# Transformer trunk: SSD and attention mixer, two FFNs, convolution module

A Trainium2 kernel in Tile, and a series of changes to it. Each change is traced through the code, then its result is given.

The kernel runs 256 tokens of width 1024 through a mixer of state-space and attention heads, an FFN, a convolution module and a second FFN, with a normalization at each `boundary`. `Flow` streams the weights as [128, 2048] chunks through 3 `wr` slots, and `split` turns each into a high part on ScalarE and a low part on VectorE, kept in 5 `wh` and 5 `wl` slots. `mm3` forms each product from three matmuls in PSUM. Side work is written as generators that `tick` advances between matmuls, with flags in `flow.ready` to order them. Tile slots and data dependencies order the engines, and `manual_schedule` keeps the PE in code order.

## The inputs

The reference program's inputs, by name, type and shape:

~~~text
x: float32 [1, 256, 1024]
mix_w_in: float32 [1, 1024, 3080]
ssd_conv_w: float32 [1, 4, 1024]
ssd_conv_b: float32 [1, 1024]
ssd_dt_bias: float32 [1, 8]
ssd_a_log: float32 [1, 8]
ssd_d: float32 [1, 8]
ssd_norm_w: float32 [1, 512]
mix_w_out: float32 [1, 1024, 1024]
conv_w_pw1: float32 [1, 1024, 2048]
conv_b_pw1: float32 [1, 2048]
conv_dw_w: float32 [1, 31, 1024]
conv_dw_b: float32 [1, 1024]
conv_ln_g: float32 [1, 1024]
conv_ln_b: float32 [1, 1024]
conv_w_pw2: float32 [1, 1024, 1024]
conv_b_pw2: float32 [1, 1024]
ffn_w_gate: float32 [2, 1024, 2816]
ffn_w_up: float32 [2, 1024, 2816]
ffn_w_down: float32 [2, 2816, 1024]
ln_mix_g: float32 [2, 1024]
ln_mix_b: float32 [2, 1024]
ln_ffn_g: float32 [2, 1024]
ln_ffn_b: float32 [2, 1024]
~~~

## The kernel

This version passes the check below.

~~~python
from contextlib import ExitStack
import numpy as np
import concourse.bass as bass
import concourse.tile as tile
from concourse import mybir
from concourse.masks import make_identity
from concourse._compat import with_exitstack
F32 = mybir.dt.float32
F32R = mybir.dt.float32r
AF = mybir.ActivationFunctionType
ALU = mybir.AluOpType
AX = mybir.AxisListType
PSUM = bass.MemoryType.PSUM
P = 128
S = 256
D = 1024
KT = D // P
HID = 2816
NJ = HID // P
CONF = 31
PAD = CONF - 1
ALPHA = 4.0 ** 0.25
EPS = 1e-5
NEG = -1e30
C_CW, C_CB, C_BPW, C_DW, C_DB, C_LG, C_LB, C_WDT = 0, 32, 40, 56, 304, 312, 320, 328
NPRM = 392
R_SSD, NSSD, R_LN, R_BP2 = 0, 536, 536, 536 + 8 * 1024
N_IN, N_OUT, N_FFN, N_PW1, N_PW2 = 12, 4, 33, 8, 4
NCHUNK = N_IN + N_OUT + 2 * N_FFN + N_PW1 + N_PW2
RING = 5
NX = 3
PE_T = [6, 6, 6, 7, 7, 8, 8, 10]
POOL_T = [11, 11, 11, 11, 11, 10, 10, 8]
class Flow:
    def __init__(self, nc, pool, w):
        self.nc, self.pool, self.w = nc, pool, w
        self.raw, self.parts = [], []
        self.steps = 0
        self.pieces = [4, 2, 2] + [2] * (NCHUNK - 3)
        self.todo = [(i, c) for i, n in enumerate(self.pieces) for c in range(n)]
        self.pos = 0
        self.done = 0
        self.tasks = []
        self.n = 0
        self.hold = False
        self.ready = set()
    def load(self, c=None):
        i = len(self.raw) if c is None or c == 0 else len(self.raw) - 1
        if i >= NCHUNK:
            return
        if i == len(self.raw):
            self.raw.append(self.pool.tile([P, 2048], F32, name=f"wr{i}", tag="wr", bufs=3))
        if c is None:
            self.nc.sync.dma_start(self.raw[i], self.w[i])
        else:
            n = 2048 // self.pieces[i]
            self.nc.sync.dma_start(self.raw[i][:, c * n:(c + 1) * n],
                                   self.w[i][:, c * n:(c + 1) * n])
    def split(self):
        nc = self.nc
        i, c = self.todo[self.steps]
        self.steps += 1
        if c == 0:
            while len(self.raw) < min(i + 3, NCHUNK):
                self.load()
            self.parts.append(
                (self.pool.tile([P, 2048], F32R, name=f"wh{i}", tag="wh", bufs=RING),
                 self.pool.tile([P, 2048], F32R, name=f"wl{i}", tag="wl", bufs=RING)))
        n = 2048 // self.pieces[i]
        sl = slice(c * n, (c + 1) * n)
        hi, lo = self.parts[i]
        nc.scalar.activation(hi[:, sl], self.raw[i][:, sl], AF.Copy)
        nc.vector.tensor_sub(lo[:, sl], self.raw[i][:, sl], hi[:, sl])
    def may_split(self):
        return self.steps < len(self.todo) and self.todo[self.steps][0] < self.done + RING
    def next(self):
        i = self.pos
        self.pos += 1
        while self.steps < len(self.todo) and self.todo[self.steps][0] <= i:
            self.split()
        return self.parts[i]
    def free(self, n=1):
        self.done += n
    def add(self, gen, delay=0):
        self.tasks.append([gen, delay])
    def step(self):
        for t in list(self.tasks):
            if t[1] > 0:
                t[1] -= 1
                continue
            try:
                next(t[0])
            except StopIteration:
                self.tasks.remove(t)
    def tick(self):
        self.n += 1
        if not self.hold and self.may_split():
            self.split()
        self.step()
    def drain(self):
        while self.tasks:
            self.step()
    def until(self, *names):
        while not set(names) <= self.ready:
            self.step()
@with_exitstack
def trunk(ctx: ExitStack, tc: tile.TileContext, w, prm, rows, x, xt, out):
    nc = tc.nc
    act, vec, pe, pool = nc.scalar, nc.vector, nc.tensor, nc.gpsimd
    cp = ctx.enter_context(tc.tile_pool(name="cp", bufs=1))
    wp = ctx.enter_context(tc.tile_pool(name="wp", bufs=1))
    pacc = ctx.enter_context(tc.tile_pool(name="pacc", bufs=4, space=PSUM))
    pgu = ctx.enter_context(tc.tile_pool(name="pgu", bufs=2, space=PSUM))
    pms = ctx.enter_context(tc.tile_pool(name="pms", bufs=2, space=PSUM))
    ctx.enter_context(tc.manual_schedule(engines={mybir.EngineType.PE}))
    flow = Flow(nc, wp, w)
    tick = flow.tick
    def acc_bank(name):
        return pacc.tile([P, 512], F32, name=name, tag="acc")
    def acc4(n):
        return [[acc_bank(f"{n}{t}{f}") for f in range(2)] for t in range(2)]
    def misc(name):
        return pms.tile([P, 512], F32, name=name, tag="misc")
    def gu(name):
        return pgu.tile([P, 512], F32, name=name, tag="gu")
    def mm3(o, lh, ll, rh, rl, start, stop):
        pe.matmul(o, lh, rh, start=start, stop=False)
        pe.matmul(o, lh, rl, start=False, stop=False)
        pe.matmul(o, ll, rh, start=False, stop=stop)
    def half(t):
        return slice(t * P, (t + 1) * P)
    def cols(f):
        return slice(f * 512, (f + 1) * 512)
    xh = cp.tile([P, KT, S], F32R, name="xh")
    xl = cp.tile([P, KT, S], F32R, name="xl")
    xtok = cp.tile([P, 2, D], F32, name="xtok")
    prmt = cp.tile([P, NPRM], F32, name="prmt")
    ident = cp.tile([P, P], F32, name="ident")
    make_identity(nc, ident)
    mhalf = cp.tile([P, 4], F32, name="mhalf")
    pool.memset(mhalf, -0.5)
    def rsqrt(dst, src, scale, n):
        t = cp.tile([P, n], F32, name="rs", tag=f"rs{n}", bufs=4)
        if scale == 1.0:
            pool.tensor_scalar(t, src, EPS, None, op0=ALU.add)
        else:
            pool.tensor_scalar(t, src, scale, EPS, op0=ALU.mult, op1=ALU.add)
        pool.tensor_tensor(dst, t, mhalf[:, :n], ALU.pow)
    def ln_rows(i):
        t = cp.tile([P, 2, D], F32, name=f"gb{i}", tag="lngb")
        nc.sync.dma_start(t, rows[R_LN + i * 2 * D:R_LN + (i + 1) * 2 * D]
                          .rearrange("(a d) -> a d", a=2).partition_broadcast(P))
        return t
    class Norm:
        def __init__(self, n, acc, gb, alpha):
            self.n, self.acc, self.gb, self.alpha = n, acc, gb, alpha
            self.st = [cp.tile([P, 2, 6], F32, name=f"st{n}{t}", tag=f"st{t}") for t in range(2)]
            self.mv = [cp.tile([P, 2], F32, name=f"mv{n}{t}", tag=f"mv{t}") for t in range(2)]
            self.rstd = [cp.tile([P, 1], F32, name=f"rd{n}{t}", tag=f"rd{t}") for t in range(2)]
        def sum(self, t, f):
            r = xtok[:, t, cols(f)]
            if self.alpha == 1.0:
                vec.tensor_add(r, self.acc[t][f], r)
            else:
                vec.scalar_tensor_tensor(r, r, self.alpha, self.acc[t][f],
                                         op0=ALU.mult, op1=ALU.add)
            vec.bn_stats(self.st[t][:, f, :], r)
        def stat(self, t):
            vec.bn_aggr(self.mv[t], self.st[t])
            rsqrt(self.rstd[t], self.mv[t][:, 1:2], 1.0, 1)
            for f in range(2):
                r = xtok[:, t, cols(f)]
                vec.scalar_tensor_tensor(r, r, self.mv[t][:, 0:1], self.gb[:, 0, cols(f)],
                                         op0=ALU.subtract, op1=ALU.mult)
        def fin(self, t, f):
            r = xtok[:, t, cols(f)]
            vec.scalar_tensor_tensor(r, r, self.rstd[t], self.gb[:, 1, cols(f)],
                                     op0=ALU.mult, op1=ALU.add)
        def flip(self, t, f):
            ps = misc(f"lt{self.n}{t}{f}")
            for i in range(4):
                pe.transpose(ps[:, half(i)], xtok[:, t, half(4 * f + i)], ident)
            src = ps.rearrange("p (i t) -> p i t", i=4)
            hi, lo = [v[:, 4 * f:4 * f + 4, half(t)] for v in (xh, xl)]
            act.activation(hi, src, AF.Copy)
            return lambda: vec.tensor_sub(lo, src, hi)
    def boundary(n, tail, acc, gb, head, alpha=ALPHA):
        nm = Norm(n, acc, gb, alpha)
        while flow.may_split():
            flow.split()
        flow.hold = True
        tail(0, 0, (0, 1))
        nm.sum(0, 0)
        tail(0, 1, (0, 1))
        nm.sum(0, 1)
        nm.stat(0)
        tail(1, 0, (0, 1))
        nm.fin(0, 0)
        nm.fin(0, 1)
        if head is None:
            for f in range(2):
                nc.sync.dma_start(out[0, half(0), cols(f)], xtok[:, 0, cols(f)])
            nm.sum(1, 0)
            tail(1, 1, (0, 1))
            nm.sum(1, 1)
            nm.stat(1)
            for f in range(2):
                nm.fin(1, f)
                nc.sync.dma_start(out[0, half(1), cols(f)], xtok[:, 1, cols(f)])
            return
        tail(1, 1, (0,))
        lo0 = nm.flip(0, 0)
        nm.sum(1, 0)
        tail(1, 1, (1,))
        flow.free(2)
        lo1 = nm.flip(0, 1)
        lo0()
        lo1()
        nm.sum(1, 1)
        nm.stat(1)
        nm.fin(1, 0)
        nm.fin(1, 1)
        def middle():
            flow.hold = False
            l0 = nm.flip(1, 0)
            l1 = nm.flip(1, 1)
            l0()
            l1()
        head(middle)
    def wstat(name):
        hi, lo = flow.next()
        o = gu(name).rearrange("p (c t) -> p c t", c=2)
        for c in range(2):
            for k in range(KT):
                sl = slice(k * 256 + c * P, k * 256 + (c + 1) * P)
                mm3(o[:, c, :], hi[:, sl], lo[:, sl], xh[:, k, :], xl[:, k, :],
                    k == 0, k == KT - 1)
                if k % 4 == 3:
                    if c == 1 and k == KT - 1:
                        flow.free()
                    tick()
        return o
    def by_halves(name, evac):
        def head(middle):
            ch = [flow.next() for _ in range(NX)]
            for t in range(2):
                banks = [gu(f"{name}{t}{b}") for b in range(2)]
                for i, (hi, lo) in enumerate(ch):
                    o = banks[i % 2][:, (i // 2) * 256:(i // 2) * 256 + 256]
                    for k in range(KT):
                        sl = slice(k * 256, (k + 1) * 256)
                        mm3(o, xh[:, k, half(t)], xl[:, k, half(t)], hi[:, sl], lo[:, sl],
                            k == 0, k == KT - 1)
                        if k == 3:
                            tick()
                    if t == 1:
                        flow.free()
                    flow.add(evac(i, t, o))
                    tick()
                if t == 0:
                    middle()
        return head
    def xstat_out(acc, lh, ll, ks):
        for n, kk in enumerate(ks[:-2]):
            hi, lo = flow.next()
            for j, k in enumerate(kk):
                for t in range(2):
                    for f in range(2):
                        sl = slice(j * 1024 + f * 512, j * 1024 + f * 512 + 512)
                        mm3(acc[t][f], lh[k][:, half(t)], ll[k][:, half(t)], hi[:, sl], lo[:, sl],
                            n == 0 and j == 0, False)
                    if j == 1 and t == 1:
                        flow.free()
                    tick()
        ch = [flow.next() for _ in range(2)]
        def tail(t, f, parts):
            for n in parts:
                hi, lo = ch[n]
                for j, k in enumerate(ks[n - 2]):
                    sl = slice(j * 1024 + f * 512, j * 1024 + f * 512 + 512)
                    mm3(acc[t][f], lh[k][:, half(t)], ll[k][:, half(t)], hi[:, sl], lo[:, sl],
                        False, n == 1 and j == 1)
                tick()
        return tail
    class Ffn:
        def __init__(self, n):
            self.n, self.h = n, {}
        def head(self, scope, middle):
            self.st, self.fp = scope
            by_halves(f"fh{self.n}", self.evac)(middle)
        def tiles(self, j):
            self.h[j] = tuple(self.fp.tile([P, S], F32R, name=f"{a}{self.n}_{j}", tag=a, bufs=7)
                              for a in ("hh", "hl"))
            return self.h[j]
        def evac(self, i, t, o):
            if t == 0:
                self.tiles(i)
            hh, hl = self.h[i]
            sg = self.fp.tile([P, P], F32, name="sgt", tag="sgt", bufs=3)
            act.activation(sg, o[:, :P], AF.Silu)
            vec.tensor_mul(sg, sg, o[:, P:])
            yield
            ps = misc(f"ht{i}{t}")
            pe.transpose(ps[:, :P], sg, ident)
            act.activation(hh[:, half(t)], ps[:, :P], AF.Copy)
            vec.tensor_sub(hl[:, half(t)], ps[:, :P], hh[:, half(t)])
        def side(self, j, o):
            hh, hl = self.tiles(j)
            sg = self.fp.tile([P, S], F32, name="sg", tag="sg", bufs=3)
            h = self.fp.tile([P, S], F32, name="h", tag="h", bufs=3)
            act.activation(sg, o[:, 0, :], AF.Silu)
            yield
            vec.tensor_mul(h, sg, o[:, 1, :])
            act.activation(hh, h, AF.Copy)
            vec.tensor_sub(hl, h, hh)
        def run(self):
            nd = NJ // 2
            acc = None
            for j in range(NX, NJ):
                o = wstat(f"f{self.n}_{j}")
                flow.add(self.side(j, o))
                if j % 2 == 1 and j < NJ - 1:
                    d = (j - 3) // 2
                    if acc is None:
                        acc = acc4(f"fa{self.n}")
                    hi, lo = flow.next()
                    for i in range(2):
                        hh, hl = self.h[2 * d + i]
                        for t in range(2):
                            for f in range(2):
                                sl = slice(i * 1024 + f * 512, i * 1024 + f * 512 + 512)
                                mm3(acc[t][f], hh[:, half(t)], hl[:, half(t)],
                                    hi[:, sl], lo[:, sl], d == 0 and i == 0, False)
                            if i == 1 and t == 1:
                                flow.free()
                            tick()
            flow.drain()
            ch = [flow.next() for _ in range(2)]
            def tail(t, f, parts):
                for n in parts:
                    hi, lo = ch[n]
                    for i in range(2):
                        hh, hl = self.h[2 * (nd - 2 + n) + i]
                        sl = slice(i * 1024 + f * 512, i * 1024 + f * 512 + 512)
                        mm3(acc[t][f], hh[:, half(t)], hl[:, half(t)], hi[:, sl], lo[:, sl],
                            False, n == 1 and i == 1)
                    tick()
            return acc, tail
    l0 = ExitStack()
    lp = l0.enter_context(tc.tile_pool(name="l0", bufs=1))
    def tk(name, dt=F32):
        return lp.tile([P, S], dt, name=name, tag="tk", bufs=16)
    xtr = wp.tile([P, KT, S], F32, name="xtr", tag="wr", bufs=3)
    wdt = lp.tile([P, 64], F32, name="wdt")
    rowt = lp.tile([P, NSSD], F32, name="rowt")
    nc.sync.dma_start(wdt, prm[:, C_WDT:C_WDT + 64])
    xt3 = xt.rearrange("(k p) t -> p k t", p=P)
    pdt = misc("pdt")
    def dt_mm(t, k):
        pe.matmul(pdt[:, t * 8:t * 8 + 8], xtr[:, k, half(t)], wdt[:, 8 * k:8 * k + 8],
                  start=k == 0, stop=k == KT - 1)
    for c in range(4):
        ks = slice(2 * c, 2 * c + 2)
        nc.sync.dma_start(xtr[:, ks, :], xt3[:, ks, :])
        if c:
            flow.load(c - 1)
        act.activation(xh[:, ks, :], xtr[:, ks, :], AF.Copy)
        vec.tensor_sub(xl[:, ks, :], xtr[:, ks, :], xh[:, ks, :])
        for k in range(2 * c, 2 * c + 2):
            dt_mm(0, k)
    flow.load(3)
    flow.load(0)
    nc.sync.dma_start(prmt, prm)
    flow.load(1)
    nc.sync.dma_start(rowt, rows[R_SSD:R_SSD + NSSD].partition_broadcast(P))
    dtb, alog, dsk, nw = rowt[:, 0:8], rowt[:, 8:16], rowt[:, 16:24], rowt[:, 24:536]
    tri = lp.tile([P, 384], F32, name="tri")
    pool.memset(tri, 1.0)
    for c in (0, 256):
        pool.affine_select(tri[:, c:c + P], tri[:, c:c + P], pattern=[[1, P]],
                           compare_op=ALU.is_ge, fill=0.0, base=0, channel_multiplier=-1)
    dist = lp.tile([P, 384], F32, name="dist")
    for c, b in ((0, 0), (128, -128), (256, 0)):
        pool.iota(dist[:, c:c + P], pattern=[[1, P]], base=b, channel_multiplier=-1,
                  allow_small_or_imprecise_dtypes=True)
        if c != 128:
            pool.affine_select(dist[:, c:c + P], dist[:, c:c + P], pattern=[[-1, P]],
                               compare_op=ALU.is_ge, fill=NEG, base=0, channel_multiplier=1)
    sel32 = lp.tile([8, 8], F32, name="sel32")
    pool.memset(sel32, 0.0)
    pool.affine_select(sel32, sel32, pattern=[[1, 8]], compare_op=ALU.not_equal,
                       fill=1.0, base=0, channel_multiplier=-1)
    sel = lp.tile([8, 8], F32R, name="sel")
    pool.tensor_copy(sel, sel32)
    qs = lp.tile([P, 4], F32, name="qs")
    for h in range(8):
        pool.memset(qs[(h % 2) * 64:(h % 2) * 64 + 64, h // 2:h // 2 + 1], 0.125 * 2.0 ** (h + 1))
    xbc, ready = {}, flow.ready
    def conv4(o, tiles):
        a = [lp.tile([P, S], F32, name=f"ca{c}", tag="ca", bufs=4) for c in tiles]
        cw = [prmt[:, C_CW + 4 * c:C_CW + 4 * c + 4] for c in tiles]
        for i, c in enumerate(tiles):
            act.activation(a[i], o[:, i, :], AF.Identity, scale=cw[i][:, 3:4],
                           bias=prmt[:, C_CB + c:C_CB + c + 1])
        yield
        for s in (1, 2, 3):
            for i in range(2):
                vec.scalar_tensor_tensor(a[i][:, s:], o[:, i, :S - s], cw[i][:, 3 - s:4 - s],
                                         a[i][:, s:], op0=ALU.mult, op1=ALU.add)
            if s == 2:
                yield
        yield
        for i, c in enumerate(tiles):
            xbc[c] = tk(f"xbc{c}")
            act.activation(xbc[c], a[i], AF.Silu)
            ready.add(c)
    u, dt, e, rr, r2, ser, nadt = [lp.tile([P, 2, 8], F32, name=n) for n in
                                   ("u", "dt", "e", "rr", "r2", "ser", "nadt")]
    aexp = lp.tile([P, 8], F32, name="aexp")
    acs = lp.tile([P, 16], F32, name="acs")
    cth = lp.tile([8, S], F32R, name="cth")
    ctl = lp.tile([8, S], F32R, name="ctl")
    cbm = lp.tile([P, 2, 384], F32, name="cbm")
    xdt = lp.tile([P, 2, 8, 64], F32, name="xdt")
    xsd = lp.tile([P, 2, 8, 64], F32, name="xsd")
    ys = [xsd[:, t].rearrange("p h d -> p (h d)") for t in range(2)]
    tri0, ones = tri[:, 0:P], tri[:, P:2 * P]
    def ssd():
        for k in range(KT):
            dt_mm(1, k)
        yield
        vec.tensor_add(u, pdt[:, :16].rearrange("p (t h) -> p t h", t=2),
                       dtb[:, None, :].to_broadcast([P, 2, 8]))
        vec.tensor_scalar(e, u, -1.0, None, op0=ALU.mult)
        vec.tensor_tensor(e, e, u, ALU.min)
        while not {4, 5, 6, 7} <= ready:
            yield
        for g in range(2):
            pcb = misc(f"pcb{g}")
            pe.matmul(pcb[:, 0:256], xbc[4 + g][:, 0:P], xbc[6 + g], start=True, stop=True)
            pe.matmul(pcb[:, 256:384], xbc[4 + g][:, P:], xbc[6 + g][:, P:], start=True, stop=True)
            vec.tensor_mul(cbm[:, g, :], pcb[:, :384], tri)
            yield
        while not {0, 1, 2, 3} <= ready:
            yield
        act.activation(e, e, AF.Exp)
        act.activation(aexp, alog, AF.Exp)
        yield
        vec.tensor_scalar(rr, e, 2.0, None, op0=ALU.add)
        vec.reciprocal(rr, rr)
        vec.tensor_mul(rr, rr, e)
        vec.tensor_mul(r2, rr, rr)
        yield
        vec.tensor_scalar(ser, r2, 2.0 / 17, None, op0=ALU.mult)
        for m in (15, 13, 11, 9):
            vec.scalar_tensor_tensor(ser, ser, 2.0 / m, r2, op0=ALU.add, op1=ALU.mult)
        yield
        for m in (7, 5, 3):
            vec.scalar_tensor_tensor(ser, ser, 2.0 / m, r2, op0=ALU.add, op1=ALU.mult)
        vec.scalar_tensor_tensor(ser, ser, 2.0, rr, op0=ALU.add, op1=ALU.mult)
        vec.scalar_tensor_tensor(dt, u, 0.0, ser, op0=ALU.max, op1=ALU.add)
        vec.tensor_mul(nadt, dt, aexp[:, None, :].to_broadcast([P, 2, 8]))
        yield
        pcs = misc("pcs")
        pe.matmul(pcs[:, 0:8], tri0, nadt[:, 0, :], start=True, stop=True)
        pe.matmul(pcs[:, 8:16], ones, nadt[:, 0, :], start=True, stop=False)
        pe.matmul(pcs[:, 8:16], tri0, nadt[:, 1, :], start=False, stop=True)
        vec.tensor_scalar(acs, pcs[:, :16], -1.0, None, op0=ALU.mult)
        pct = misc("pct")
        pe.matmul(pct[:8, 0:P], nadt[:, 0, :], tri0, start=True, stop=True)
        pe.matmul(pct[:8, P:S], nadt[:, 0, :], ones, start=True, stop=False)
        pe.matmul(pct[:8, P:S], nadt[:, 1, :], tri0, start=False, stop=True)
        act.activation(cth, pct[:8, :S], AF.Copy)
        vec.tensor_sub(ctl, pct[:8, :S], cth)
        yield
        for t in range(2):
            px = misc(f"px{t}")
            for c in range(4):
                pe.transpose(px[:, half(c)], xbc[c][:, half(t)], ident)
            px3 = px.rearrange("p (h d) -> p h d", h=8)
            vec.tensor_mul(xdt[:, t], px3, dt[:, t, :][:, :, None].to_broadcast([P, 8, 64]))
            vec.tensor_mul(xsd[:, t], px3, dsk[:, :, None].to_broadcast([P, 8, 64]))
            yield
        py = [acc_bank(f"py{t}") for t in range(2)]
        ems = {}
        def decay(h):
            pb = misc(f"pb{h}")
            sl = sel[:, h:h + 1].to_broadcast([8, P])
            pe.matmul(pb[:, :S], sl, cth, start=True, stop=False)
            pe.matmul(pb[:, :S], sl, ctl, start=False, stop=True)
            em = lp.tile([P, 384], F32, name=f"em{h}", tag="em", bufs=3)
            act.activation(em[:, 0:256], pb[:, 0:256], AF.Relu, bias=acs[:, h:h + 1])
            act.activation(em[:, 256:384], pb[:, P:256], AF.Relu, bias=acs[:, 8 + h:9 + h])
            act.activation(em, em, AF.Exp, scale=-1.0)
            vec.tensor_mul(em, em, cbm[:, h // 4, :])
            ems[h] = em
        def apply(h):
            em = ems.pop(h)
            hs = slice(h * 64, h * 64 + 64)
            pe.matmul(py[0][:, hs], em[:, 0:P], xdt[:, 0, h, :], start=True, stop=True)
            pe.matmul(py[1][:, hs], em[:, P:256], xdt[:, 0, h, :], start=True, stop=False)
            pe.matmul(py[1][:, hs], em[:, 256:384], xdt[:, 1, h, :], start=False, stop=True)
        for h in range(8):
            decay(h)
            if h:
                apply(h - 1)
            yield
        yield
        apply(7)
        yield
        for t in range(2):
            vec.tensor_add(ys[t], py[t], ys[t])
        ready.add("y")
    qk = {}
    def qk_evac(o, n, scaled):
        for c in range(2):
            qk[n + c] = tk(f"qk{n + c}")
            act.activation(qk[n + c], o[:, c, :], AF.Copy,
                           scale=qs[:, n + c:n + c + 1] if scaled else 1.0)
        ready.add(f"qk{n}")
        yield
    def xstat_in(n):
        ch = [flow.next() for _ in range(2)]
        o = []
        for t in range(2):
            o.append(gu(f"{n}{t}"))
            for k in range(KT):
                hi, lo = ch[k // 4]
                sl = slice((k % 4) * 512, (k % 4) * 512 + 512)
                mm3(o[t], xh[:, k, half(t)], xl[:, k, half(t)], hi[:, sl], lo[:, sl],
                    k == 0, k == KT - 1)
                if t == 1 and k % 4 == 3:
                    flow.free()
                if k % 2 == 1:
                    tick()
            yield o[t]
    v = lp.tile([P, 2, 512], F32, name="v")
    sm = lp.tile([P, 8, 2], F32, name="sm")
    mx = lp.tile([P, 8, 2], F32, name="mx")
    mh, ml = {}, {}
    pts = {}
    def softmax(hs):
        scs = {}
        def scores(h):
            b, c = (h % 2) * 64, h // 2
            ps = misc(f"ps{h}")
            pe.matmul(ps[:, 0:P], qk[c][b:b + 64, 0:P], qk[4 + c][b:b + 64, 0:P],
                      start=True, stop=True)
            pe.matmul(ps[:, P:384], qk[c][b:b + 64, P:], qk[4 + c][b:b + 64, :],
                      start=True, stop=True)
            sc = lp.tile([P, 384], F32, name=f"sc{h}", tag="sc", bufs=3)
            for t, sl in ((0, slice(0, P)), (1, slice(P, 384))):
                vec.tensor_tensor_reduce(sc[:, sl], ps[:, sl], dist[:, sl], -(2.0 ** -(h + 1)),
                                         3e38, ALU.add, ALU.min, mx[:, h, t:t + 1])
                act.activation(sc[:, sl], sc[:, sl], AF.Exp, scale=-1.0, bias=mx[:, h, t:t + 1],
                               accum_out=sm[:, h, t:t + 1])
            scs[h] = sc
        def flip(h):
            pt = misc(f"pt{h}")
            for i in range(3):
                pe.transpose(pt[:, half(i)], scs[h][:, half(i)], ident)
            pts[h] = lp.tile([P, 384], F32, name=f"pts{h}", tag="pts", bufs=4)
            act.activation(pts[h], pt[:, :384], AF.Copy)
        for h in hs:
            scores(h)
            yield
            if h > hs[0]:
                flip(h - 1)
                yield
        yield
        flip(hs[-1])
        ready.add(f"p{hs[-1]}")
    def attend(hs):
        po = gu(f"po{hs[0]}").rearrange("p (t d) -> p t d", t=2)
        for h in hs:
            o = slice((h % 4) * 64, (h % 4) * 64 + 64)
            vs = slice(h * 64, h * 64 + 64)
            pe.matmul(po[:, 0, o], pts[h][:, 0:P], v[:, 0, vs], start=True, stop=True)
            pe.matmul(po[:, 1, o], pts[h][:, P:256], v[:, 0, vs], start=True, stop=False)
            pe.matmul(po[:, 1, o], pts[h][:, 256:384], v[:, 1, vs], start=False, stop=True)
        rs = lp.tile([P, 4, 2], F32, name=f"rs{hs[0]}", tag="rsm", bufs=2)
        vec.reciprocal(rs, sm[:, hs[0]:hs[0] + 4, :])
        at = lp.tile([P, 2, 256], F32, name=f"at{hs[0]}", tag="at", bufs=1)
        for t in range(2):
            vec.tensor_mul(at[:, t].rearrange("p (h d) -> p h d", h=4),
                           po[:, t].rearrange("p (h d) -> p h d", h=4),
                           rs[:, :, t][:, :, None].to_broadcast([P, 4, 64]))
        yield
        for c in range(2):
            to_k(hs[0] // 2 + c, [at[:, t, half(c)] for t in range(2)])
            yield
    def to_k(k, srcs):
        pt = misc(f"mt{k}")
        for t in range(2):
            pe.transpose(pt[:, half(t)], srcs[t], ident)
        mh[k], ml[k] = tk(f"mh{k}", F32R), tk(f"ml{k}", F32R)
        act.activation(mh[k], pt[:, :S], AF.Copy)
        vec.tensor_sub(ml[k], pt[:, :S], mh[k])
    ss = lp.tile([P, 2, 2], F32, name="ss")
    rg = lp.tile([P, 2, 2], F32, name="rg")
    def gated(t, pz):
        y = ys[t]
        zs = lp.tile([P, 512], F32, name=f"zs{t}", tag="zs", bufs=1)
        act.activation(zs, pz, AF.Silu)
        vec.tensor_mul(y, y, zs)
        ready.add(f"z{t}")
        yield
        for g in range(2):
            sq = lp.tile([P, S], F32, name=f"sq{t}{g}", tag="ca", bufs=4)
            act.activation(sq, y[:, g * 256:(g + 1) * 256], AF.Square,
                           accum_out=ss[:, t, g:g + 1])
        rsqrt(rg[:, t, :], ss[:, t, :], 1.0 / 256, 2)
        yield
        for g in range(2):
            sl = slice(g * 256, (g + 1) * 256)
            vec.scalar_tensor_tensor(y[:, sl], y[:, sl], rg[:, t, g:g + 1], nw[:, sl],
                                     op0=ALU.mult, op1=ALU.mult)
        if t == 1:
            yield
            while "p7" not in ready:
                yield
            for c in range(4):
                to_k(4 + c, [ys[t][:, half(c)] for t in range(2)])
                if c % 2:
                    yield
    for n, tiles in enumerate(((4, 5), (6, 7), (0, 1), (2, 3))):
        o = wstat(f"xbc{tiles[0]}")
        flow.add(conv4(o, tiles))
        if n == 0:
            flow.add(ssd(), 1)
    for t, o in enumerate(xstat_in("v")):
        act.activation(v[:, t, :], o, AF.Copy)
    for n, (name, c) in enumerate((("q", 0), ("k", 4), ("q", 2), ("k", 6))):
        o = wstat(f"{name}{c}")
        flow.add(qk_evac(o, c, name == "q"))
        if n == 1:
            flow.add(softmax(range(0, 4)), 1)
    nc.sync.dma_start(xtok, x[0].rearrange("(t p) d -> p t d", p=P))
    gb = ln_rows(0)
    flow.until("p3", "qk6", "y")
    flow.add(attend(range(0, 4)))
    flow.step()
    flow.add(softmax(range(4, 8)), 1)
    for t, o in enumerate(xstat_in("z")):
        flow.add(gated(t, o))
    flow.until("p7", "z1")
    flow.add(attend(range(4, 8)))
    flow.step()
    flow.step()
    acc = acc4("op")
    tail = xstat_out(acc, mh, ml, [(0, 1), (2, 3), (4, 5), (6, 7)])
    flow.drain()
    dg, dgn = [None], sum(PE_T)
    def to_ffn0():
        l0.close()
        dgp = ctx.enter_context(tc.tile_pool(name="dg", bufs=1))
        dg[0] = dgp.tile([P, dgn, P], F32, name="dg")
        return scope("f0")
    def scope(name):
        st = ExitStack()
        return st, st.enter_context(tc.tile_pool(name=name, bufs=1))
    dw = prmt[:, C_DW:C_DW + 8 * CONF].rearrange("p (c k) -> p c k", c=8)
    def diagonals():
        n = 0
        for c in range(8):
            for k in range(PE_T[c]):
                act.activation(dg[0][:, n, :], ident, AF.Copy, scale=dw[:, c, k:k + 1])
                n += 1
                yield
                yield
    f0 = Ffn(0)
    boundary(0, tail, acc, gb, lambda m: f0.head(to_ffn0(), m))
    flow.add(diagonals(), 4)
    gb = ln_rows(1)
    acc, tail = f0.run()
    co = []
    def to_conv():
        f0.st.close()
        co.append(ctx.enter_context(tc.tile_pool(name="co", bufs=1)))
        return scope("ci")
    class Conv:
        def head(self, middle):
            self.st, self.p = to_conv()
            self.zt = co[0].tile([P, 2, D], F32, name="zt")
            self.bp2 = co[0].tile([P, D], F32, name="bp2")
            nc.sync.dma_start(self.bp2, rows[R_BP2:R_BP2 + D].partition_broadcast(P))
            self.st4 = co[0].tile([P, 2, 4, 6], F32, name="st4")
            self.pt = {}
            self.live = []
            by_halves("pwh", self.evac)(middle)
        def evac(self, c, t, o):
            xc = self.p.tile([P, 256], F32, name=f"xc{c}{t}", tag="xc", bufs=3)
            act.activation(xc, o, AF.Copy)
            yield
            if t == 0:
                self.pt[c] = acc_bank(f"pt{c}").rearrange("p (c t) -> p c t", c=2)
            for i in range(2):
                pe.transpose(self.pt[c][:, i, half(t)], xc[:, half(i)], ident)
            if t == 1:
                self.glu(c, self.pt.pop(c))
        def glu(self, c, o):
            if c > 3:
                flow.until(f"add{c - 4}")
            sg = self.p.tile([P, S], F32, name=f"sg{c}", tag="sg", bufs=2)
            act.activation(sg, o[:, 1, :], AF.Sigmoid, bias=prmt[:, C_BPW + 8 + c:C_BPW + 9 + c])
            hp = self.p.tile([P, PAD + S], F32, name=f"hp{c}", tag="hp", bufs=4)
            vec.memset(hp[:, :PAD], 0.0)
            vec.scalar_tensor_tensor(hp[:, PAD:], o[:, 0, :], prmt[:, C_BPW + c:C_BPW + c + 1], sg,
                                     op0=ALU.add, op1=ALU.mult)
            self.live.append(c)
            flow.add(self.taps_pe(c, hp), 1)
            flow.add(self.taps_pool(c, hp), 1)
        def taps_pe(self, c, hp):
            while c > 3 and f"add{c - 4}" not in flow.ready:
                yield
            pc = acc_bank(f"pc{c}")[:, :S]
            n0, n = sum(PE_T[:c]), PE_T[c]
            for k in range(n):
                pe.matmul(pc, dg[0][:, n0 + k, :], hp[:, k:k + S], start=k == 0, stop=k == n - 1)
                if k % 2 == 1:
                    yield
            flow.add(self.taps_dve(c, hp, pc))
        def taps_dve(self, c, hp, pc):
            for k in range(PE_T[c], CONF - POOL_T[c]):
                vec.scalar_tensor_tensor(pc, hp[:, k:k + S], dw[:, c, k:k + 1], pc,
                                         op0=ALU.mult, op1=ALU.add)
                if (k - PE_T[c]) % 2 == 1:
                    yield
            while f"pool{c}" not in flow.ready:
                yield
            yield
            a = self.p.tile([P, S], F32, name=f"hc{c}", tag="hc", bufs=2)
            vec.tensor_add(a, pc, self.ap[c])
            flow.ready.add(f"add{c}")
            yield
            ps = misc(f"ct{c}")
            for t in range(2):
                pe.transpose(ps[:, half(t)], a[:, half(t)], ident)
            act.activation(self.zt[:, :, half(c)], ps[:, :S].rearrange("p (t c) -> p t c", t=2),
                           AF.Copy)
            flow.ready.add(f"zt{c}")
            if c % 2 == 1:
                while f"zt{c - 1}" not in flow.ready:
                    yield
                for t in range(2):
                    vec.bn_stats(self.st4[:, t, c // 2, :],
                                 self.zt[:, t, (c - 1) * P:(c + 1) * P])
                flow.ready.add(f"st{c}")
        ap = {}
        def taps_pool(self, c, hp):
            while c > 2 and f"add{c - 3}" not in flow.ready:
                yield
            ap = self.ap[c] = self.p.tile([P, S], F32, name=f"ap{c}", tag="ap", bufs=3)
            for k in range(CONF - POOL_T[c], CONF):
                if k == CONF - POOL_T[c]:
                    act.activation(ap, hp[:, k:k + S], AF.Identity, scale=dw[:, c, k:k + 1],
                                   bias=prmt[:, C_DB + c:C_DB + c + 1])
                else:
                    pr = self.p.tile([P, S], F32, name=f"pr{c}{k}", tag="pr", bufs=4)
                    act.activation(pr, hp[:, k:k + S], AF.Copy, scale=dw[:, c, k:k + 1])
                    pool.tensor_tensor(ap, ap, pr, ALU.add)
                yield
            flow.ready.add(f"pool{c}")
        def run(self):
            for c in range(NX, 8):
                self.glu(c, wstat(f"pw{c}"))
            flow.until("st1", "st3", "st5", "st7")
            self.st.close()
            self.st, p = scope("cl")
            zt = self.zt
            mv = p.tile([P, 2, 2], F32, name="cmv")
            rstd = p.tile([P, 2], F32, name="crs")
            for t in range(2):
                vec.bn_aggr(mv[:, t, :], self.st4[:, t])
            rsqrt(rstd, mv[:, :, 1], 1.0, 2)
            mh, ml = {}, {}
            for f in range(2):
                for t in range(2):
                    z = zt[:, t, cols(f)]
                    vec.tensor_scalar(z, z, mv[:, t, 0:1], rstd[:, t:t + 1],
                                      op0=ALU.subtract, op1=ALU.mult)
            for c in range(8):
                ps = misc(f"cb{c}")
                for t in range(2):
                    pe.transpose(ps[:, half(t)], zt[:, t, half(c)], ident)
                sw = p.tile([P, S], F32, name=f"sw{c}", tag="sw", bufs=3)
                mh[c] = p.tile([P, S], F32R, name=f"ch{c}")
                ml[c] = p.tile([P, S], F32R, name=f"cl{c}")
                act.activation(sw, ps[:, :S], AF.Silu, scale=prmt[:, C_LG + c:C_LG + c + 1],
                               bias=prmt[:, C_LB + c:C_LB + c + 1])
                vec.tensor_copy(mh[c], sw)
                vec.tensor_sub(ml[c], sw, mh[c])
            def residual():
                yield
                for t in range(2):
                    vec.scalar_tensor_tensor(xtok[:, t, :], xtok[:, t, :], ALPHA, self.bp2,
                                             op0=ALU.mult, op1=ALU.add)
                    yield
            flow.add(residual())
            acc = acc4("p2")
            tail = xstat_out(acc, mh, ml, [(0, 1), (2, 3), (4, 5), (6, 7)])
            flow.drain()
            return acc, tail
    cv = Conv()
    boundary(1, tail, acc, gb, cv.head)
    gb = ln_rows(2)
    acc, tail = cv.run()
    def to_ffn1():
        cv.st.close()
        return scope("f1")
    f1 = Ffn(1)
    boundary(2, tail, acc, gb, lambda m: f1.head(to_ffn1(), m), alpha=1.0)
    gb = ln_rows(3)
    acc, tail = f1.run()
    boundary(3, tail, acc, gb, None)
    f1.st.close()
def _chunks(i):
    w_in, w_out = i['mix_w_in'][0], i['mix_w_out'][0]
    def ws(*blocks):
        c = np.concatenate([b.reshape(KT, P, 1, P) for b in blocks], axis=2)
        return c.transpose(1, 0, 2, 3).reshape(P, 2048)
    def cols(m, c):
        return m[:, c * P:(c + 1) * P]
    def rows2(m, c):
        return m[c * 256:(c + 1) * 256].reshape(2, P, D).transpose(1, 0, 2).reshape(P, 2048)
    def half(m, c):
        return m[c * 512:(c + 1) * 512].reshape(4, P, 512).transpose(1, 0, 2).reshape(P, 2048)
    out = []
    def block(c):
        return [half(w_in[:, c:c + 512], h) for h in range(2)]
    out += [ws(cols(w_in, c), cols(w_in, c + 1)) for c in (20, 22, 16, 18)]
    out += block(1024)
    out += [ws(cols(w_in, c), cols(w_in, c + 1)) for c in (0, 4, 2, 6)]
    out += block(1536)
    out += [rows2(w_out, c) for c in range(4)]
    def ffn(n):
        g, u, d = i['ffn_w_gate'][n], i['ffn_w_up'][n], i['ffn_w_down'][n]
        for j in range(NJ):
            out.append(ws(cols(g, j), cols(u, j)))
            if j % 2 == 1 and j >= 3:
                out.append(rows2(d, (j - 3) // 2))
        out.append(rows2(d, NJ // 2 - 1))
    ffn(0)
    for c in range(8):
        out.append(ws(cols(i['conv_w_pw1'][0], c), cols(i['conv_w_pw1'][0], 8 + c)))
    out += [rows2(i['conv_w_pw2'][0], c) for c in range(4)]
    ffn(1)
    return np.stack(out)
def _params(i):
    def tiles(a, n):
        return a.reshape(n, P, -1).transpose(1, 0, 2).reshape(P, -1)
    prm = np.concatenate([
        tiles(i['ssd_conv_w'][0].T, 8), tiles(i['ssd_conv_b'][0], 8), tiles(i['conv_b_pw1'][0], 16),
        tiles(i['conv_dw_w'][0].T, 8), tiles(i['conv_dw_b'][0], 8),
        tiles(i['conv_ln_g'][0], 8), tiles(i['conv_ln_b'][0], 8),
        tiles(i['mix_w_in'][0][:, 3072:3080], 8)], axis=1)
    rows = np.concatenate(
        [i['ssd_dt_bias'][0], i['ssd_a_log'][0], i['ssd_d'][0], i['ssd_norm_w'][0]]
        + [i[n][l] for l in range(2) for n in
           ('ln_mix_g', 'ln_mix_b', 'ln_ffn_g', 'ln_ffn_b')]
        + [i['conv_b_pw2'][0]])
    return prm, rows
def kernel(**inputs):
    import concourse.bacc as _bacc
    import concourse.tile as _tile
    from concourse.bass_utils import run_bass_kernel_spmd as _run
    i = {k: np.asarray(v) for k, v in inputs.items()}
    prm, rows = _params(i)
    host = {'in_w_dram': _chunks(i), 'in_prm_dram': prm, 'in_rows_dram': rows,
            'in_x_dram': i['x'], 'in_xt_dram': i['x'][0].T}
    nc = _bacc.Bacc("TRN2", target_bir_lowering=False, num_devices=1)
    arrays, args = {}, []
    for name, a in host.items():
        a = np.ascontiguousarray(a)
        arrays[name] = a
        args.append(nc.dram_tensor(name, a.shape, mybir.dt.from_np(a.dtype),
                                   kind="ExternalInput").ap())
    args.append(nc.dram_tensor("out_0_dram", (1, S, D), F32, kind="ExternalOutput").ap())
    with _tile.TileContext(nc) as tc:
        trunk(tc, *args)
    r = _run(nc, [arrays], core_ids=[0])
    return r.results[0]["out_0_dram"]
~~~

## The check

Each version is built for the chip and then run in the instruction-level simulator with its race detector on. The run must end, and the outputs must be finite and agree with the reference within bounds. A version can fail by a data race (a PSUM bank conflict among them), a semaphore race, a deadlock, NaN or inf, wrong values, a read of memory that it has not written, or a refusal by the build. The simulator fills memory that was never written with NaN and refuses most reads of bytes that still belong to an earlier tile. Tile gives a tile its slot at its first write; tiles of one tag take their slots in the order in which the code first writes them, while other ready work may be reordered; a deadlock over slots is found when the kernel is built.

## Change 1, to the kernel above

~~~diff
--- before.py
+++ after.py
@@ -112,7 +112,7 @@
     pacc = ctx.enter_context(tc.tile_pool(name="pacc", bufs=4, space=PSUM))
     pgu = ctx.enter_context(tc.tile_pool(name="pgu", bufs=2, space=PSUM))
     pms = ctx.enter_context(tc.tile_pool(name="pms", bufs=2, space=PSUM))
-    ctx.enter_context(tc.manual_schedule(engines={mybir.EngineType.PE}))
+    ctx.enter_context(tc.manual_schedule())
     flow = Flow(nc, wp, w)
     tick = flow.tick
     def acc_bank(name):
@@ -699,8 +699,6 @@
             if t == 1:
                 self.glu(c, self.pt.pop(c))
         def glu(self, c, o):
-            if c > 3:
-                flow.until(f"add{c - 4}")
             sg = self.p.tile([P, S], F32, name=f"sg{c}", tag="sg", bufs=2)
             act.activation(sg, o[:, 1, :], AF.Sigmoid, bias=prmt[:, C_BPW + 8 + c:C_BPW + 9 + c])
             hp = self.p.tile([P, PAD + S], F32, name=f"hp{c}", tag="hp", bufs=4)
~~~

The change calls `manual_schedule()` without its `engines` list, where only the PE was named, and removes from `glu` the `flow.until` wait on `add{c - 4}`. Two things are to be checked: whether every reader of `hp{c - 4}` can run before the `memset` that first writes `hp{c}`, and whether `taps_pe`'s remaining wait keeps `pc{c}` behind the release of an `acc` bank.

`by_halves` ticks twice per `(i, t)`, and `glu(0)` runs at the third tick of the `t == 1` pass. `taps_pe(0)` spends 6 taps, and `taps_dve(0)` starts in the third tick of the `wstat` for c = 3. It covers k = 6 to 19, two per step, and its six steps up to the end of the `wstat` for c = 4 reach k = 17. `glu(4)` then emits `vec.memset(hp[:, :PAD], 0.0)`, the first write of `hp4`, while `hp0` to `hp3` hold the 4 slots.

With no `engines` list VectorE also keeps code order, and the Trainium skill's PSUM page gives its queue as strict FIFO. The memset waits for `hp0`, `hp0` waits for the VectorE taps k = 18 and 19, and those stand behind the memset. The circle is closed.

`pc4` takes the bank of `pc0`, and `taps_pe(4)` still waits for `add0`, set after `vec.tensor_add(a, pc, self.ap[c])`. That order is right, but this add is also behind the memset, so neither `pc4` nor `ap3` gets its slot.

Verdict: it deadlocks.

Result: the version deadlocked.

~~~text
DeadlockException: Deadlock detected!
Tile wr61_3955 (needed by I-3956, InstDMACopy from kernel.py::54) is waiting for a slot of tag 'wr' of pool 'wp' (bufs=3); all of that tag's slots are held by wr58_3671, wr59_3737, wr60_3829.
Tile hp4_3854 (needed by I-3855, InstMemset from kernel.py::705) is waiting for a slot of tag 'hp' of pool 'ci' (bufs=4); all of that tag's slots are held by hp0_3529, hp1_3575, hp2_3634, hp3_3721.
Tile ap3_3934 (needed by I-3935, InstActivation from kernel.py::754) is waiting for a slot of tag 'ap' of pool 'ci' (bufs=3); all of that tag's slots are held by ap0_3569, ap1_3628, ap2_3688.
If the tiles on a line above must be live at the same time, raise bufs= for their tag or give some of them another tag.
  line 877, in kernel: with _tile.TileContext(nc) as tc:
~~~

## Change 2, to the kernel above

~~~diff
--- before.py
+++ after.py
@@ -112,7 +112,7 @@
     pacc = ctx.enter_context(tc.tile_pool(name="pacc", bufs=4, space=PSUM))
     pgu = ctx.enter_context(tc.tile_pool(name="pgu", bufs=2, space=PSUM))
     pms = ctx.enter_context(tc.tile_pool(name="pms", bufs=2, space=PSUM))
-    ctx.enter_context(tc.manual_schedule(engines={mybir.EngineType.PE}))
+    ctx.enter_context(tc.manual_schedule())
     flow = Flow(nc, wp, w)
     tick = flow.tick
     def acc_bank(name):
@@ -748,8 +748,6 @@
                 flow.ready.add(f"st{c}")
         ap = {}
         def taps_pool(self, c, hp):
-            while c > 2 and f"add{c - 3}" not in flow.ready:
-                yield
             ap = self.ap[c] = self.p.tile([P, S], F32, name=f"ap{c}", tag="ap", bufs=3)
             for k in range(CONF - POOL_T[c], CONF):
                 if k == CONF - POOL_T[c]:
~~~

The change calls `manual_schedule()` without its `engines` list, where only the PE was named, and removes from `taps_pool` the wait on `add{c - 3}`. Two things are to be checked: whether all work that releases `ap{c - 3}` can run before the ScalarE write that opens `ap{c}`, and whether `glu`'s remaining wait on `add{c - 4}` keeps the `hp` slots in a workable order.

`taps_pool(0)` has 11 taps, k = 20 to 30, one per step, and first runs at the fifth of the 6 ticks of the `t == 1` pass in `by_halves`. Each `wstat` adds 4 ticks, so at the second tick of the `wstat` for c = 4 eight taps are out, up to k = 27. `taps_pool(3)`, added by `glu(3)` with a delay of 1, runs later in that tick, and its `AF.Identity` activation opens `ap3`. `ap0`, `ap1` and `ap2` hold the 3 slots.

`ap0` is released by `vec.tensor_add(a, pc, self.ap[c])`, which needs the GpSimd adds of k = 28, 29 and 30. Each add needs a `pr` copied by ScalarE. With no `engines` list ScalarE keeps code order, and the Trainium skill's PSUM page gives its queue as strict FIFO. `ap3` waits for `ap0`, `ap0` for those three copies, and the copies stand behind the write of `ap3`.

`glu(4)` still waits for `add0`, so the memset of `hp4` follows every reader of `hp0`. That order is workable alone, but the add before it waits in the circle, and the kernel deadlocks.

Verdict: it deadlocks.

Result: the version deadlocked.

~~~text
DeadlockException: Deadlock detected!
Tile ap3_3788 (needed by I-3789, InstActivation from kernel.py::754) is waiting for a slot of tag 'ap' of pool 'ci' (bufs=3); all of that tag's slots are held by ap0_3569, ap1_3628, ap2_3688.
Tile wr61_4014 (needed by I-4015, InstDMACopy from kernel.py::54) is waiting for a slot of tag 'wr' of pool 'wp' (bufs=3); all of that tag's slots are held by wr58_3671, wr59_3737, wr60_3834.
If the tiles on a line above must be live at the same time, raise bufs= for their tag or give some of them another tag.
  line 877, in kernel: with _tile.TileContext(nc) as tc:
~~~

## Change 3, to the kernel above

~~~diff
--- before.py
+++ after.py
@@ -95,7 +95,9 @@
     def tick(self):
         self.n += 1
         if not self.hold and self.may_split():
-            self.split()
+            behind = self.todo[self.steps][0] <= self.pos
+            if behind or self.n % 2 == 0:
+                self.split()
         self.step()
     def drain(self):
         while self.tasks:
@@ -112,7 +114,7 @@
     pacc = ctx.enter_context(tc.tile_pool(name="pacc", bufs=4, space=PSUM))
     pgu = ctx.enter_context(tc.tile_pool(name="pgu", bufs=2, space=PSUM))
     pms = ctx.enter_context(tc.tile_pool(name="pms", bufs=2, space=PSUM))
-    ctx.enter_context(tc.manual_schedule(engines={mybir.EngineType.PE}))
+    ctx.enter_context(tc.manual_schedule())
     flow = Flow(nc, wp, w)
     tick = flow.tick
     def acc_bank(name):
@@ -826,12 +828,10 @@
     def half(m, c):
         return m[c * 512:(c + 1) * 512].reshape(4, P, 512).transpose(1, 0, 2).reshape(P, 2048)
     out = []
-    def block(c):
-        return [half(w_in[:, c:c + 512], h) for h in range(2)]
-    out += [ws(cols(w_in, c), cols(w_in, c + 1)) for c in (20, 22, 16, 18)]
-    out += block(1024)
-    out += [ws(cols(w_in, c), cols(w_in, c + 1)) for c in (0, 4, 2, 6)]
-    out += block(1536)
+    for c in (20, 22, 16, 18, 0, 2, 4, 6):
+        out.append(ws(cols(w_in, c), cols(w_in, c + 1)))
+    for c in (1024, 1536):
+        out += [half(w_in[:, c:c + 512], 0), half(w_in[:, c:c + 512], 1)]
     out += [rows2(w_out, c) for c in range(4)]
     def ffn(n):
         g, u, d = i['ffn_w_gate'][n], i['ffn_w_up'][n], i['ffn_w_down'][n]
~~~

The change makes `tick` split on every second call unless the split is behind, calls `manual_schedule()` without its `engines` list, and reorders the input-projection chunks in `_chunks`. Two things are to be checked: whether the slower splitting still has each `wh` and `wl` written before its matmuls, and whether the chunks stand in the order in which `trunk` takes them through `flow.next`.

`next` calls `split` under `while self.steps < len(self.todo) and self.todo[self.steps][0] <= i:` before it returns `self.parts[i]`. A tick that skips on an odd `n` leaves the piece to a later tick or to `next`. Callers hold at most 3 unfreed chunks (`NX`), below `RING` = 5. `split` of chunk i loads raw tiles up to i + 2; a slot is free for the last of them at the latest once all pieces before chunk i, which stand earlier in `todo`, and the readers of `xtr` are done, and the last readers of `xtr`, `dt_mm(1, k)`, stand on the PE behind matmuls of chunks 0 and 1 alone. Each `wh` and `wl` is therefore written before its matmuls.

`trunk` takes positions 0 to 3 for the four `xbc` pairs, 4 and 5 for `xstat_in("v")`, 6 to 9 for q0, k4, q2, k6, and 10 and 11 for `xstat_in("z")`. `_chunks` now puts column blocks 0, 2, 4, 6 at 4 to 7, the halves of column 1024 at 8 and 9, and those of 1536 at 10 and 11.

So `v` is formed from blocks 0 to 3, read in the layout of `half` although `ws` packed them. q0 gets blocks 4 and 5, k4 gets 6 and 7, and q2 and k6 get the value weights. Every chunk is [128, 2048], so nothing is refused: the attention output is finite and wrong.

Verdict: it gives wrong values.

Result: the version gave wrong values.

~~~text
output 0 (1, 256, 1024): relative error 6.380e-02 (under 2e-2 is asked for); farthest at (0, 0, 563): -0.8671905398368835 for -0.33368632197380066
~~~

## Change 4, to the kernel above

~~~diff
--- before.py
+++ after.py
@@ -95,7 +95,9 @@
     def tick(self):
         self.n += 1
         if not self.hold and self.may_split():
-            self.split()
+            behind = self.todo[self.steps][0] <= self.pos
+            if behind or self.n % 2 == 0:
+                self.split()
         self.step()
     def drain(self):
         while self.tasks:
@@ -112,7 +114,7 @@
     pacc = ctx.enter_context(tc.tile_pool(name="pacc", bufs=4, space=PSUM))
     pgu = ctx.enter_context(tc.tile_pool(name="pgu", bufs=2, space=PSUM))
     pms = ctx.enter_context(tc.tile_pool(name="pms", bufs=2, space=PSUM))
-    ctx.enter_context(tc.manual_schedule(engines={mybir.EngineType.PE}))
+    ctx.enter_context(tc.manual_schedule())
     flow = Flow(nc, wp, w)
     tick = flow.tick
     def acc_bank(name):
@@ -699,8 +701,6 @@
             if t == 1:
                 self.glu(c, self.pt.pop(c))
         def glu(self, c, o):
-            if c > 3:
-                flow.until(f"add{c - 4}")
             sg = self.p.tile([P, S], F32, name=f"sg{c}", tag="sg", bufs=2)
             act.activation(sg, o[:, 1, :], AF.Sigmoid, bias=prmt[:, C_BPW + 8 + c:C_BPW + 9 + c])
             hp = self.p.tile([P, PAD + S], F32, name=f"hp{c}", tag="hp", bufs=4)
@@ -711,8 +711,6 @@
             flow.add(self.taps_pe(c, hp), 1)
             flow.add(self.taps_pool(c, hp), 1)
         def taps_pe(self, c, hp):
-            while c > 3 and f"add{c - 4}" not in flow.ready:
-                yield
             pc = acc_bank(f"pc{c}")[:, :S]
             n0, n = sum(PE_T[:c]), PE_T[c]
             for k in range(n):
@@ -731,7 +729,6 @@
             yield
             a = self.p.tile([P, S], F32, name=f"hc{c}", tag="hc", bufs=2)
             vec.tensor_add(a, pc, self.ap[c])
-            flow.ready.add(f"add{c}")
             yield
             ps = misc(f"ct{c}")
             for t in range(2):
@@ -748,8 +745,6 @@
                 flow.ready.add(f"st{c}")
         ap = {}
         def taps_pool(self, c, hp):
-            while c > 2 and f"add{c - 3}" not in flow.ready:
-                yield
             ap = self.ap[c] = self.p.tile([P, S], F32, name=f"ap{c}", tag="ap", bufs=3)
             for k in range(CONF - POOL_T[c], CONF):
                 if k == CONF - POOL_T[c]:
@@ -826,12 +821,10 @@
     def half(m, c):
         return m[c * 512:(c + 1) * 512].reshape(4, P, 512).transpose(1, 0, 2).reshape(P, 2048)
     out = []
-    def block(c):
-        return [half(w_in[:, c:c + 512], h) for h in range(2)]
-    out += [ws(cols(w_in, c), cols(w_in, c + 1)) for c in (20, 22, 16, 18)]
-    out += block(1024)
-    out += [ws(cols(w_in, c), cols(w_in, c + 1)) for c in (0, 4, 2, 6)]
-    out += block(1536)
+    for c in (20, 22, 16, 18, 0, 2, 4, 6):
+        out.append(ws(cols(w_in, c), cols(w_in, c + 1)))
+    for c in (1024, 1536):
+        out += [half(w_in[:, c:c + 512], 0), half(w_in[:, c:c + 512], 1)]
     out += [rows2(w_out, c) for c in range(4)]
     def ffn(n):
         g, u, d = i['ffn_w_gate'][n], i['ffn_w_up'][n], i['ffn_w_down'][n]
~~~

The change thins the splits in `tick`, calls `manual_schedule()` without its `engines` list, removes the `add` waits and flag from `Conv`, and reorders the input-projection chunks in `_chunks`. Two things are to be checked: whether `hp`, `ap` and `acc` slots are released by work that can run before their next first writes, and whether the chunk order matches the `flow.next` calls in `trunk`.

`self.step()` still runs on every tick, so thinner splits move no tap. `taps_pool(0)` emits k = 20 at the fifth of the 6 ticks of the `t == 1` pass and one tap per tick after that. At the second tick of the `wstat` for c = 4 it emits k = 27. In that tick `taps_pool(3)`, no longer waiting, emits the ScalarE write that opens `ap3`, with all 3 slots held by `ap0` to `ap2`.

ScalarE now keeps code order. `ap0` ends at `vec.tensor_add(a, pc, self.ap[c])`, which needs the `pr` copies of k = 28 to 30, and these follow `ap3` on ScalarE. `ap3` waits for `ap0`, and `ap0` waits for work behind `ap3`. Raw slots stop turning over too, since later splits copy on ScalarE. The memset of `hp4`, ahead of VectorE taps k = 18 and 19 that read `hp0`, and `pc4` both come later in the code.

The chunk order is a second fault: `xstat_in("v")` takes positions 4 and 5, which now hold blocks 0 to 3, the q weights. It would give wrong values, but the slot circle is met first, while the kernel is built.

Verdict: it deadlocks.

Result: the version deadlocked.

~~~text
DeadlockException: Deadlock detected!
Tile wr58_3887 (needed by I-3888, InstDMACopy from kernel.py::54) is waiting for a slot of tag 'wr' of pool 'wp' (bufs=3); all of that tag's slots are held by wr55_3538, wr56_3635, wr57_3748.
Tile ap3_3770 (needed by I-3771, InstActivation from kernel.py::751) is waiting for a slot of tag 'ap' of pool 'ci' (bufs=3); all of that tag's slots are held by ap0_3561, ap1_3614, ap2_3672.
If the tiles on a line above must be live at the same time, raise bufs= for their tag or give some of them another tag.
  line 872, in kernel: with _tile.TileContext(nc) as tc:
~~~

## Change 5, to the kernel above

~~~diff
--- before.py
+++ after.py
@@ -112,7 +112,7 @@
     pacc = ctx.enter_context(tc.tile_pool(name="pacc", bufs=4, space=PSUM))
     pgu = ctx.enter_context(tc.tile_pool(name="pgu", bufs=2, space=PSUM))
     pms = ctx.enter_context(tc.tile_pool(name="pms", bufs=2, space=PSUM))
-    ctx.enter_context(tc.manual_schedule(engines={mybir.EngineType.PE}))
+    ctx.enter_context(tc.manual_schedule())
     flow = Flow(nc, wp, w)
     tick = flow.tick
     def acc_bank(name):
@@ -711,8 +711,6 @@
             flow.add(self.taps_pe(c, hp), 1)
             flow.add(self.taps_pool(c, hp), 1)
         def taps_pe(self, c, hp):
-            while c > 3 and f"add{c - 4}" not in flow.ready:
-                yield
             pc = acc_bank(f"pc{c}")[:, :S]
             n0, n = sum(PE_T[:c]), PE_T[c]
             for k in range(n):
~~~

The change calls `manual_schedule()` without its `engines` list, where only the PE was named, and removes from `taps_pe` the wait on `add{c - 4}`. Two things are to be checked: whether `pc{c}` gets an `acc` bank whose earlier readers all stand ahead of its first matmul, and whether the code order of every engine's instructions, the `wr` loads included, can run to the end.

In `glu`, `flow.until(f"add{c - 4}")` stands ahead of `flow.add(self.taps_pe(c, hp), 1)`, and no line removes a flag from `ready`. The deleted loop therefore found its flag set on every call, and the emitted order is unchanged. The `acc` tiles open as `pt0`, `pt1`, `pt2`, `pc0` to `pc7` over 4 banks. `pc4` takes the bank of `pc0`, after `vec.tensor_add(a, pc, self.ap[c])`, its last reader; `pc1` to `pc3` take banks already read in `glu(0)` to `glu(2)`.

With every engine in code order, `hp4` and `ap3` open after `add0`, which follows all taps of c = 0. `wh` of chunk i needs i < `self.done + RING`, so the matmuls of chunk i - 5 stand ahead. A raw tile i + 2 loads at the split of i, after every piece of i - 1.

Besides raw tiles i and i + 1, only `xtr` can then hold a slot, still to be read by `dt_mm(1, k)`. It may hold back later raw loads and their splits, but the PE reaches those matmuls at the second tick of the second `wstat` with chunks 0 and 1 alone. `xtr` is freed. The tiles of the other tags, the 2 `gu` and 2 `misc` banks among them, are read in the code ahead of the next first write of their slot, so every queue runs to its end.

Verdict: it passes the check.

Result: the version passed the check.

## Change 6, on top of change 5

~~~diff
--- before.py
+++ after.py
@@ -699,8 +699,6 @@
             if t == 1:
                 self.glu(c, self.pt.pop(c))
         def glu(self, c, o):
-            if c > 3:
-                flow.until(f"add{c - 4}")
             sg = self.p.tile([P, S], F32, name=f"sg{c}", tag="sg", bufs=2)
             act.activation(sg, o[:, 1, :], AF.Sigmoid, bias=prmt[:, C_BPW + 8 + c:C_BPW + 9 + c])
             hp = self.p.tile([P, PAD + S], F32, name=f"hp{c}", tag="hp", bufs=4)
@@ -729,7 +727,6 @@
             yield
             a = self.p.tile([P, S], F32, name=f"hc{c}", tag="hc", bufs=2)
             vec.tensor_add(a, pc, self.ap[c])
-            flow.ready.add(f"add{c}")
             yield
             ps = misc(f"ct{c}")
             for t in range(2):
@@ -746,8 +743,6 @@
                 flow.ready.add(f"st{c}")
         ap = {}
         def taps_pool(self, c, hp):
-            while c > 2 and f"add{c - 3}" not in flow.ready:
-                yield
             ap = self.ap[c] = self.p.tile([P, S], F32, name=f"ap{c}", tag="ap", bufs=3)
             for k in range(CONF - POOL_T[c], CONF):
                 if k == CONF - POOL_T[c]:
@@ -824,12 +819,10 @@
     def half(m, c):
         return m[c * 512:(c + 1) * 512].reshape(4, P, 512).transpose(1, 0, 2).reshape(P, 2048)
     out = []
-    def block(c):
-        return [half(w_in[:, c:c + 512], h) for h in range(2)]
-    out += [ws(cols(w_in, c), cols(w_in, c + 1)) for c in (20, 22, 16, 18)]
-    out += block(1024)
-    out += [ws(cols(w_in, c), cols(w_in, c + 1)) for c in (0, 4, 2, 6)]
-    out += block(1536)
+    for c in (20, 22, 16, 18, 0, 2, 4, 6):
+        out.append(ws(cols(w_in, c), cols(w_in, c + 1)))
+    for c in (1024, 1536):
+        out += [half(w_in[:, c:c + 512], 0), half(w_in[:, c:c + 512], 1)]
     out += [rows2(w_out, c) for c in range(4)]
     def ffn(n):
         g, u, d = i['ffn_w_gate'][n], i['ffn_w_up'][n], i['ffn_w_down'][n]
~~~

The change removes the waits on `add` flags from `glu` and `taps_pool`, along with the line that sets the flag, and reorders the input-projection chunks in `_chunks`. Two things are to be checked: whether `hp{c - 4}` and `ap{c - 3}` can be released before the first writes of `hp{c}` and `ap{c}`, and whether the chunk order matches the `flow.next` calls in `trunk`.

`glu(4)` runs after the 4 ticks of its `wstat`, when `taps_dve(0)` has emitted k = 6 to 17; the memset of `hp4` now stands ahead of VectorE taps k = 18 and 19, which read `hp0`. Two ticks earlier in the code, `taps_pool(3)` takes its first step and ScalarE's `AF.Identity` write opens `ap3`. `taps_pool(0)`, one tap per tick from k = 20, has reached k = 27 there, and `ap0`, `ap1`, `ap2` fill the 3 slots.

The version it starts from already holds ScalarE to code order. `ap3` needs `ap0` released; that takes `vec.tensor_add(a, pc, self.ap[c])`, which takes the GpSimd adds of k = 28, 29 and 30, and their `pr` copies are ScalarE work behind `ap3`. The circle closes on one queue, ahead of the `hp4` fault in code order. Later splits copy on ScalarE, so the `wr` loads run out of slots as well.

The chunk order holds another fault: `trunk` takes positions 4 and 5 for `v` and 6 for q0, where blocks 0 to 3 and then 4 and 5 now stand. Those values would be wrong, but the deadlock is found at the build, before any value exists.

Verdict: it deadlocks.

Result: the version deadlocked.

~~~text
DeadlockException: Deadlock detected!
Tile ap3_3788 (needed by I-3789, InstActivation from kernel.py::749) is waiting for a slot of tag 'ap' of pool 'ci' (bufs=3); all of that tag's slots are held by ap0_3569, ap1_3628, ap2_3688.
Tile wr61_3977 (needed by I-3978, InstDMACopy from kernel.py::54) is waiting for a slot of tag 'wr' of pool 'wp' (bufs=3); all of that tag's slots are held by wr58_3671, wr59_3737, wr60_3834.
If the tiles on a line above must be live at the same time, raise bufs= for their tag or give some of them another tag.
  line 870, in kernel: with _tile.TileContext(nc) as tc:
~~~
